# A change to a kernel

A Trainium2 kernel in Tile. Each change is traced through the code before it is run; then its result is given, and at the end why.

## The inputs

From the reference program:

~~~python
D_MODEL = 1024
BATCH = 1
SEQ = 1024
DEPTH = 1
EPS = 1e-6
CHUNK = 128
GM_GROUPS = 8
GM_GROUP_DIM = 64
GM_WIDTH = GM_GROUPS * GM_GROUP_DIM
WINDOW = 128
Q_HEADS = 8
KV_HEADS = 2
Q_PER_KV = Q_HEADS // KV_HEADS
HEAD_DIM = 64
ATTN_WIDTH = Q_HEADS * HEAD_DIM
KV_WIDTH = KV_HEADS * HEAD_DIM
REL_BUCKETS = 32
REL_MAX_EXACT = REL_BUCKETS // 2
REL_MAX_DIST = 128
N_GROUPS_MOE = 4
EXPERTS_PER_GROUP = 4
N_EXPERTS = N_GROUPS_MOE * EXPERTS_PER_GROUP
TOP_K = 2
EXPERT_FF = 512
MASK_VALUE = -1e30
SPLIT_SIZES = (GM_WIDTH, GM_WIDTH, ATTN_WIDTH, KV_WIDTH, KV_WIDTH, D_MODEL, D_MODEL)
SPLIT_POINTS = tuple(int(v) for v in np.cumsum(SPLIT_SIZES)[:-1])
IN_WIDTH = int(sum(SPLIT_SIZES))
kernel_name = "hybrid_gmlp_swa_sink_hiermoe_block"
_drawn_inputs = setup_inputs
def setup_inputs(seed: int = 0) -> dict:
    key = jax.random.key(seed)
    ks = jax.random.split(key, 20)
    f32 = jnp.float32
    nrm = lambda k, shape, scale: jax.random.normal(k, shape, f32) * scale
    L = DEPTH
    return {
        "x": jax.random.normal(ks[0], (BATCH, SEQ, D_MODEL), f32),
        "attn_norm_g": 1.0 + nrm(ks[1], (L, D_MODEL), 0.02),
        "w_in": nrm(ks[2], (L, D_MODEL, IN_WIDTH), D_MODEL ** -0.5),
        "gm_v_norm_g": 1.0 + nrm(ks[3], (L, GM_WIDTH), 0.02),
        "gm_w_spatial": nrm(ks[4], (L, GM_GROUPS, CHUNK, CHUNK), CHUNK ** -0.5),
        "gm_b_spatial": 1.0 + nrm(ks[5], (L, GM_GROUPS, CHUNK), 0.02),
        "attn_sinks": nrm(ks[6], (L, Q_HEADS), 0.5),
        "rel_bias": nrm(ks[7], (REL_BUCKETS, Q_HEADS), 0.5),
        "w_proj_a": nrm(ks[8], (L, GM_WIDTH, D_MODEL), GM_WIDTH ** -0.5),
        "w_proj_b": nrm(ks[9], (L, ATTN_WIDTH, D_MODEL), ATTN_WIDTH ** -0.5),
        "w_out": nrm(ks[10], (L, D_MODEL, D_MODEL), D_MODEL ** -0.5),
        "ffn_norm_g": 1.0 + nrm(ks[11], (L, D_MODEL), 0.02),
        "router_group_w": nrm(ks[12], (L, D_MODEL, N_GROUPS_MOE), D_MODEL ** -0.5),
        "router_group_b": nrm(ks[13], (L, N_GROUPS_MOE), 0.01),
        "router_expert_w": nrm(ks[14], (L, N_GROUPS_MOE, D_MODEL, EXPERTS_PER_GROUP), D_MODEL ** -0.5),
        "router_expert_b": nrm(ks[15], (L, N_GROUPS_MOE, EXPERTS_PER_GROUP), 0.01),
        "expert_w_gate": nrm(ks[16], (L, N_EXPERTS, D_MODEL, EXPERT_FF), D_MODEL ** -0.5),
        "expert_w_up": nrm(ks[17], (L, N_EXPERTS, D_MODEL, EXPERT_FF), D_MODEL ** -0.5),
        "expert_w_down": nrm(ks[18], (L, N_EXPERTS, EXPERT_FF, D_MODEL), EXPERT_FF ** -0.5),
        "final_norm_g": 1.0 + nrm(ks[19], (D_MODEL,), 0.02),
    }
def setup_inputs(seed=0):
    import zlib
    import numpy as np
    out = dict(_drawn_inputs(seed))
    spreads = {}
    factors = {'attn_norm_g': 2.819,
     'gm_v_norm_g': 25.859,
     'gm_b_spatial': 14.624,
     'attn_sinks': 49.842,
     'router_group_b': 42.664,
     'router_expert_b': 64.0,
     'final_norm_g': 8.038,
     'ffn_norm_g': 8.0}
    for name, (base, spread) in spreads.items():
        noise = np.random.default_rng([zlib.crc32(name.encode()), seed]).standard_normal(out[name].shape)
        drawn = base * np.exp(spread * noise) if base else spread * noise
        out[name] = __import__('jax').numpy.asarray(drawn.astype(out[name].dtype))
    for name, factor in factors.items():
        out[name] = (out[name] * factor).astype(out[name].dtype)
    return out
~~~

## The kernel

This version passes the check below. Parts that the changes do not touch are left out, as marked.

~~~python
import math
from contextlib import ExitStack
import concourse.bass as bass
import concourse.tile as tile
from concourse import mybir
from concourse._compat import with_exitstack
from concourse.masks import make_identity
F32 = mybir.dt.float32
F32R = mybir.dt.float32r
BF16 = mybir.dt.bfloat16
I32 = mybir.dt.int32
AF = mybir.ActivationFunctionType
ALU = mybir.AluOpType
AX = mybir.AxisListType
PSUM = bass.MemoryType.PSUM
DRAM = bass.MemoryType.DRAM
P = 128
H = P // 2
S = 1024
D = 1024
KT = D // P
NT = S // P
HT = 4
HS = HT * P
NH = 8
HD = 64
GM = 512
NG = 8
NE = 16
NGRP = 4
FF = 512
FK = FF // P
EPS = 1e-6
NEG = -1e30
CAP = S
XW = D + 8
NOWHERE = 1 << 20
C_U, C_V, C_Q, C_K, C_VV, C_GA, C_GB = 0, 512, 1024, 1536, 1664, 1792, 2816
RSQRT_C2 = (2.0 ** (-26 / 27), 2.0 ** (-8 / 9), 2.0 ** (-2 / 3))
AHEAD = {('k', 1): (3, 4), ('k', 2): (5,), ('f1', 5): (6, 7), ('f1', 7): (8,), ('y', 0): (9, 10), ('y', 1): (11,)}
LATE = (5, 6, 7)
FIRST = 3
ORDER_AT = {("k", 2), ("y", 2)}
AHEAD_0 = {('f1', 5): (0, 1, 2), ('f1', 7): (3, 4, 5), ('y', 0): (6, 7, 8, 9), ('y', 1): (10, 11)}
BESIDE = {
    ("k", 1), ("k", 2), ("k", 3), ("f1", 5), ("f1", 7), ("y", 0), ("y", 1),
}
POOL_LO = (8, 9, 10, 11)
RSQRT_SEED = float(0x5F3759DF) - 2.0**31 - 13 / 27 * 2.0**23
def dram_ap(ap, offset, dims):
    return bass.AP(tensor=ap.tensor, offset=ap.offset + offset, ap=dims)
@with_exitstack
def kernel_body(
    ctx: ExitStack,
    tc: tile.TileContext,
    x: bass.AP,
    attn_norm_g: bass.AP,
    w_in: bass.AP,
    gm_v_norm_g: bass.AP,
    gm_w_spatial: bass.AP,
    gm_b_spatial: bass.AP,
# ... lines 62 to 80 left out
):
# ... lines 82 to 91 left out
    dram = ctx.enter_context(tc.tile_pool(name="dram", bufs=1, space=DRAM))
    xs_d = dram.tile([NE * CAP, XW], F32, name="xs_d")
    h_d = dram.tile([S, D], F32, name="h_d")
    bias_d = dram.tile([NH, 384], F32, name="bias_d")
    const = ctx.enter_context(tc.tile_pool(name="const", bufs=1))
    small = ctx.enter_context(tc.tile_pool(name="small", bufs=2))
    rawp = ctx.enter_context(tc.tile_pool(name="rawp", bufs=3))
    ringp = ctx.enter_context(tc.tile_pool(name="ringp", bufs=5))
    t4 = ctx.enter_context(tc.tile_pool(name="t4", bufs=6))
    slots = ctx.enter_context(tc.tile_pool(name="slots", bufs=12))
    ps = ctx.enter_context(tc.tile_pool(name="ps", bufs=1, space=PSUM))
    def tmp4(shape, dt, name):
        t = t4.tile([P, XW], F32, tag="t4", name=name)
        n = math.prod(shape[1:])
        v = t[0 : shape[0], 0:n]
        if dt != F32:
            v = v.bitcast(dt)
        if len(shape) > 2:
            names = " ".join("abc"[: len(shape) - 1])
            v = v.rearrange(
                f"p ({names}) -> p {names}", **dict(zip("abc", shape[1:]))
            )
        return v
    t2_pool = []
    def tmp2(name):
        return t2_pool[-1].tile([P, 512], F32, tag="t2", bufs=len(t2_pool) + 1, name=name)
    def slot8(shape, dt, name):
        return slots.tile(shape, dt, tag="s8", name=name)
    def ps_mm(name):
        return ps.tile([P, 512], F32, tag="mm", bufs=4, name=name)
    def ps_tp(name):
        return ps.tile([P, 512], F32, tag="tp", bufs=2, name=name)
    def ps_sc(name):
        return ps.tile([P, 512], F32, tag="sc", bufs=2, name=name)
    ident = const.tile([P, P], F32, name="ident")
    make_identity(nc, ident)
    def split_hi_lo(hi, lo, src, scale=None):
        if scale is None:
            nc.scalar.activation(hi, src, AF.Copy)
            nc.vector.tensor_tensor(lo, src, hi, ALU.subtract)
        else:
            nc.scalar.activation(hi, src, AF.Copy, scale=scale)
            nc.vector.scalar_tensor_tensor(lo, src, scale, hi, ALU.mult, ALU.subtract)
    def granule(name, srcs, lo=nc.vector):
        raw = rawp.tile([P, 1024], F32, tag="raw", name=f"raw_{name}")
        for view, src in srcs:
            nc.sync.dma_start(view(raw), src)
        w = ringp.tile([P, 2, 1024], F32R, tag="w", name=f"w_{name}")
        nc.scalar.activation(w[:, 0, :], raw, AF.Copy)
        lo.tensor_tensor(w[:, 1, :], raw, w[:, 0, :], ALU.subtract)
        return w
    def mm3(acc, lhi, llo, rhi, rlo, start, stop):
        nc.tensor.matmul(acc, lhi, rhi, start=start, stop=False)
        nc.tensor.matmul(acc, lhi, rlo, start=False, stop=False)
        nc.tensor.matmul(acc, llo, rhi, start=False, stop=stop)
    def rsqrt_steps(dst, src, n, name):
        y = small.tile([P, n], I32, tag=f"rs_y{n}", name=f"{name}_y")
        yield nc.vector.tensor_scalar(y, src.bitcast(I32), -0.5, RSQRT_SEED, ALU.mult, ALU.add)
        z = y[:].bitcast(F32)
        for i, c2 in enumerate(RSQRT_C2):
            t = small.tile([P, n], F32, tag=f"rs_t{n}", name=f"{name}_t{i}")
# ... lines 153 to 158 left out
            if i < 2:
                nxt = small.tile([P, n], F32, tag=f"rs_n{n}", name=f"{name}_n{i}")[:]
            yield nc.vector.scalar_tensor_tensor(nxt, t, -3.0 * c2, z, ALU.add, ALU.mult)
            z = nxt
    def rsqrt(*args):
        for _ in rsqrt_steps(*args):
            pass
    def rms_rstd(src, junk, name):
        ssq = small.tile([P, 1], F32, tag="ssq", name=f"{name}_ssq")
        nc.scalar.activation(junk, src, AF.Square, accum_out=ssq)
        ms = small.tile([P, 1], F32, tag="ms", name=f"{name}_ms")
        nc.vector.tensor_scalar(ms, ssq, 1.0 / D, EPS, ALU.mult, ALU.add)
        rstd = small.tile([P, 1], F32, tag="rstd", name=f"{name}_rstd")
        rsqrt(rstd[:], ms[:], 1, name)
        return rstd
    first_rows_of = [0, CAP]
    def first_row(p):
        if p == len(first_rows_of):
            first_rows_of.append(
                nc.values_load(
                    base_i[0:1, p : p + 1], engines=[mybir.EngineType.SP],
                    min_val=0, max_val=(NE - 1) * CAP,
                )
            )
        return first_rows_of[p]
    class Granules:
        def __init__(self):
            self.raw = []
            self.split_tiles = []
        def srcs(self, g):
            p, k = divmod(g, 12)
            if k < KT:
                rows = bass.ds(first_row(p) + k * P, P)
                return [(lambda r: r[:, 0:FF], wg[rows, :]), (lambda r: r[:, FF : 2 * FF], wu[rows, :])]
            return [(lambda r: r, wd[bass.ds(first_row(p) // 2 + (k - KT) * P, P), :])]
        def load(self, g):
            if g >= 12 * NE:
                return
            assert g == len(self.raw)
            if g >= 3 and g % 9 in (0, 1):
                raw = moe.tile([P, 1024], F32, tag="raw", name=f"raw_e{g}")[:]
            elif g < 3 or g % 9 in (3, 4, 5):
                raw = rawp.tile([P, 1024], F32, tag="raw", name=f"raw_e{g}")[:]
            else:
                raw = tmp4([P, 1024], F32, f"raw_e{g}")
            for view, src in self.srcs(g):
                nc.sync.dma_start(view(raw), src)
            self.raw.append(raw)
        def take(self, g):
            assert g == len(self.split_tiles)
            if g % 15 in (5, 7, 9, 11, 13):
                w = ringp.tile([P, 2, 1024], F32R, tag="w", name=f"w_e{g}")
            else:
                w = slot8([P, 2, 1024], F32R, f"w_e{g}")
            self.split_tiles.append(w)
        def fill(self, g, pool_lo=(), later=None):
            w, k = self.split_tiles[g], g % 12
            raw, hi, low = self.raw[g], w[:, 0, :], w[:, 1, :]
            if k < KT:
                f = g2T[:, k : k + 1]
                nc.scalar.activation(hi, raw, AF.Copy, scale=f)
                def lo():
                    nc.vector.scalar_tensor_tensor(low, raw, f, hi, ALU.mult, ALU.subtract)
            else:
                nc.scalar.activation(hi, raw, AF.Copy)
                eng = nc.gpsimd if k in pool_lo else nc.vector
                def lo():
                    eng.tensor_tensor(low, raw, hi, ALU.subtract)
            if later is None:
                lo()
            else:
                later.append(lo)
        def split(self, g, *args, **kw):
            if g < 4:
                self.load(g)
            self.take(g)
            self.fill(g, *args, **kw)
            if g >= 12:
                self.load(g + 9)
    granules = Granules()
    region = ExitStack()
    def load_consts():
        nc.scalar.dma_start(sinks, attn_sinks[0].partition_broadcast(P))
        nc.scalar.dma_start(misc, c_misc.partition_broadcast(P))
        nc.scalar.dma_start(
            bsT, gm_b_spatial[0].rearrange("g t -> t g"), allow_slow_non_contiguous=True
        )
        nc.scalar.dma_start(rbias[:, 0:4], router_group_b[0].partition_broadcast(P))
        nc.scalar.dma_start(
            rbias[:, 4:20], router_expert_b[0].rearrange("g e -> (g e)").partition_broadcast(P)
# ... lines 249 to 258 left out
    def setup_consts():
# ... lines 260 to 271 left out
        nc.vector.tensor_scalar(iota_h, iota_p, float(H), None, ALU.add)
        slot = tmp4([P, P], I32, "slot")
        nc.gpsimd.iota(slot, pattern=[[1, P]], base=0, channel_multiplier=0)
        nc.vector.tensor_copy(islot, slot)
    nsinks = const.tile([P, NH], F32, name="nsinks")
    sinks = const.tile([P, NH], F32, name="sinks")
    rbias = const.tile([P, 20], F32, name="rbias")
    bsT = const.tile([P, NG], F32, name="bsT")
    rw = const.tile([P, KT, 20], F32, name="rw")
    misc = const.tile([P, 48], F32, name="misc")
# ... lines 282 to 284 left out
    ones_b = const.tile([P, P], BF16, name="ones_b")
    up_b = const.tile([P, P], BF16, name="up_b")
    g2T = const.tile([P, KT], F32, name="g2T")
    ids = const.tile([P, NT], I32, name="ids")
    islot = const.tile([P, P], BF16, name="islot")
    iotas = const.tile([P, 2], F32, name="iotas")
    iota_p, iota_h = iotas[:, 0:1], iotas[:, 1:2]
    ecum = const.tile([P, NE], BF16, name="ecum")
    cnt_i = const.tile([P, NE], I32, name="cnt_i")
    dup_i = const.tile([P, NE], I32, name="dup_i")
    dup2_i = const.tile([P, NE], I32, name="dup2_i")
    start_i = const.tile([P, NE], I32, name="start_i")
    base_i = const.tile([P, NE], I32, name="base_i")
    own = const.tile([P, NE, 4], F32, name="own")
    moe = None
    with ExitStack() as dctx:
        dense = dctx.enter_context(tc.tile_pool(name="dense", bufs=1))
        t2_pool.append(dense)
        k2 = [dense.tile([P, 5 * P], F32R, name=f"k2{g}") for g in range(2)]
        klo = dense.tile([P, 5 * P], F32R, name="klo")
        vt = dense.tile([P, 5, 2, P], F32R, name="vt")
        bias = dense.tile([P, NH, 2 * P], F32, name="bias")
        def setup_bias():
            rb = small.tile([32, NH], F32, tag="rb", bufs=1, name="rb")
            nc.scalar.dma_start(rb, rel_bias)
            bk = tmp4([32, 384], F32, "bk")
            nc.scalar.dma_start(bk, c_bucket)
            mrow = tmp4([NH, 384], F32, "mrow")
            nc.scalar.dma_start(mrow, c_maskrow.partition_broadcast(NH))
            pb = ps_sc("ps_bias")
# ... lines 315 to 318 left out
            for hh in range(2):
                r = tmp4([P, 4, 2 * P], F32, f"r{hh}")
                nc.scalar.dma_start(
                    r, dram_ap(bias_d[:], hh * 4 * 384, [[1, P], [384, 4], [1, 2 * P]])
# ... lines 323 to 325 left out
        def reverse_bias(rs):
            nc.gpsimd.tensor_scalar(nsinks, sinks, -1.0, None, ALU.mult)
            anti = tmp4([P, P], F32, "anti")
            nc.gpsimd.memset(anti, 0.0)
            nc.gpsimd.affine_select(
# ... lines 331 to 344 left out
        def setup_ws(hf):
            wsT = slot8([P, 2, NG, P], F32R, f"wsT_{hf}")
            for hh in range(2):
                w = tmp4([P, 4, P], F32, f"ws{hh}_{hf}")
                nc.scalar.dma_start(
                    w, gm_w_spatial[0, 4 * hh : 4 * hh + 4].rearrange("g t s -> t g s")
# ... lines 351 to 364 left out
        def load_gB(src, name):
            g = tmp4([P, D], F32, name)
            nc.scalar.dma_start(g, src.partition_broadcast(P))
            return g
        def proj_T(acc, w, xh):
            for k in range(KT):
                mm3(
                    acc, w[:, 0, k, :], w[:, 1, k, :], xh[0][k // 4][:, k % 4, :], xh[1][k // 4][:, k % 4, :],
                    k == 0, k == KT - 1,
                )
        def col_granule(name, c0):
            return granule(
                name,
                [(lambda r: r[:].rearrange("p (k c) -> p k c", c=P),
                  w_in[:, c0 : c0 + P].rearrange("(k p) c -> p k c", p=P))],
            )[:].rearrange("p s (k c) -> p s k c", c=P)
        def row_granule(name, src, c0, i, lo=nc.vector):
            g = granule(
                f"{name}{i}",
                [(lambda r: r[:].rearrange("p (k c) -> p k c", c=512),
                  src[2 * i * P : (2 * i + 2) * P, c0 : c0 + 512].rearrange("(k p) c -> p k c", p=P))],
                lo,
            )
            return g[:].rearrange("p s (k c) -> p s k c", c=512)
        def row_granules(name, src, c0):
            return [row_granule(name, src, c0, i) for i in range(4)]
        def proj_rows(acc, lhi, llo, gs):
            for k in range(KT):
                g = gs[k // 2]
                mm3(acc, lhi(k), llo(k), g[:, 0, k % 2, :], g[:, 1, k % 2, :], k == 0, k == KT - 1)
        def normed_input(hf, got):
            n0 = hf * HT
            xts = {}
            def load(i):
                xts[i] = tmp4([P, D], F32, f"x_{n0 + i}")
                nc.sync.dma_start(xts[i], x[(n0 + i) * P : (n0 + i + 1) * P, :])
            load(0)
            gB1 = load_gB(attn_norm_g[0], f"gB1_{hf}")
            xh = [
# ... lines 404 to 406 left out
            for i in range(HT):
                n = n0 + i
                xn = tmp4([P, D], F32, f"xn_{n}")
                rstd = rms_rstd(xts[i], xn, f"n1_{n}")
                nc.vector.scalar_tensor_tensor(xn, xts[i], rstd, gB1, ALU.mult, ALU.mult)
                if i + 1 < HT:
                    load(i + 1)
                yield
                for q in range(2):
# ... lines 416 to 424 left out
                yield
            gmg = got["gmg"] = tmp4([P, GM], F32, f"gmg_{hf}")
            nc.scalar.dma_start(gmg, gm_v_norm_g[0].partition_broadcast(P))
        def first_input():
# ... lines 429 to 440 left out
        def second_input():
            got = {}
            for _ in normed_input(1, got):
                pass
            return got["xh"], got["gmg"], None
        def half(hf, xh, gmg, gs):
# ... lines 447 to 451 left out
            for i in range(HT):
# ... lines 453 to 462 left out
                st = small.tile([P, 6], F32, tag="bst", name=f"bst_{hf}_{i}")
                nc.vector.bn_stats(st, gv)
                mv = small.tile([P, 2], F32, tag="mv", name=f"mv_{hf}_{i}")
                nc.vector.bn_aggr(mv, st)
                ve = small.tile([P, 1], F32, tag="ve", name=f"ve_{hf}_{i}")
                nc.vector.tensor_scalar(ve, mv[:, 1:2], EPS, None, ALU.add)
                rs = small.tile([P, 1], F32, tag="lnrs", name=f"lnrs_{hf}_{i}")
# ... lines 470 to 555 left out
            def attn_probs(i, g):
# ... lines 557 to 561 left out
                gp = halves[g]
                sc = tmp4([P, 4, 2 * P], F32, f"sc_{n}_{g}")
                nm = small.tile([P, 4], F32, tag="nm", name=f"nm_{n}_{g}")
                den = small.tile([P, 4], F32, tag="den", name=f"den_{n}_{g}")
# ... lines 566 to 583 left out
                es = small.tile([P, 4], F32, tag="es", name=f"es_{n}_{g}")
# ... lines 585 to 587 left out
                rden = small.tile([P, 4], F32, tag="rden", name=f"rden_{n}_{g}")
# ... lines 589 to 594 left out
            def attn_values(i, g, sc):
# ... lines 596 to 599 left out
                for kb in range(nk):
                    pt = ps_tp(f"ps_pt_{n}_{g}_{kb}")
                    for c in range(4):
                        nc.tensor.transpose(
                            pt[:, c * P : (c + 1) * P], sc[:, c, kb * P : (kb + 1) * P], ident
                        )
                    pT = tmp4([P, 2, 512], F32R, f"pT_{n}_{g}_{kb}")
                    split_hi_lo(pT[:, 0, :], pT[:, 1, :], pt)
                    vb = i + kb + (2 - nk)
                    for part in range(2):
                        nc.tensor.matmul(
                            pv, vt[:, vb, g, :], pT[:, part, :],
                            start=kb + part == 0, stop=kb == nk - 1 and part == 1,
                        )
                b = tmp4([P, 4, P], F32, f"b_{n}_{g}")[gp]
                pv = pv[:].rearrange("p (c t) -> p c t", t=P)
                nc.scalar.activation(b, pv[other], AF.Copy)
                nc.vector.tensor_tensor(b, pv[gp], b, ALU.add)
                split_hi_lo(bT[0][gp, :, tiles[i]], bT[1][gp, :, tiles[i]], b)
            def gate(br, j, c_gate):
                w = col_granule(f"g{br}{j}_{hf}", c_gate + j * P)
                acc = ps_mm(f"ps_g{br}{j}_{hf}")
                proj_T(acc, w, xh)
                th = tmp2(f"th{br}{j}_{hf}")
                return th, nc.scalar.activation(th, acc, AF.Tanh, scale=0.5)
            def proj(br, j, wp, srcT):
                acc = ps_mm(f"ps_p{br}{j}_{hf}")
                pc = slice((j % 2) * P, (j % 2 + 1) * P)
                for k in range(4):
                    mm3(
                        acc, wp[:, 0, k, pc], wp[:, 1, k, pc], srcT[0][:, k, :], srcT[1][:, k, :],
                        k == 0, k == 3,
                    )
                return acc
            def wp_granule(br, j):
                cs = slice(j * P, (j + 2) * P)
                if br == "a":
                    srcs = [(lambda r: r[:].rearrange("p (k c) -> p k c", c=2 * P),
                             w_proj_a[:, cs].rearrange("(k p) c -> p k c", p=P))]
                else:
                    srcs = [
                        (lambda r, g=g: r[g * HD : (g + 1) * HD, :].rearrange("p (k c) -> p k c", c=2 * P),
                         w_proj_b[g * 256 : (g + 1) * 256, cs].rearrange("(k p) c -> p k c", p=HD))
                        for g in range(2)
                    ]
                return granule(f"p{br}{j}_{hf}", srcs)[:].rearrange("p s (k c) -> p s k c", c=2 * P)
# ... lines 646 to 675 left out
            if hf == 1:
                nonlocal moe
                dctx.close()
                moe = ctx.enter_context(tc.tile_pool(name="moe", bufs=2))
                t2_pool.append(moe)
            hs = [slot8([P, 2, D], F32, f"h{i}_{hf}") for i in range(2)]
            for i in range(HT):
                nc.sync.dma_start(hs[i // 2][:, i % 2, :], x[(t0 + i) * P : (t0 + i + 1) * P, :])
            xh_next = None
            ssq = small.tile([P, 2, HT], F32, tag="ssq4", name=f"ssq4_{hf}")
            lg = small.tile([P, 2, HT, 20], F32, tag="lg", bufs=1, name=f"lg_{hf}")
            for nh in range(2):
                gs = row_granules(f"wo{nh}_{hf}_", w_out, nh * 512)
                for i in range(HT):
                    acc = ps_mm(f"ps_o_{hf}_{nh}_{i}")
                    proj_rows(
                        acc, lambda k: ms[k // 4][0][:, k % 4, tiles[i]],
                        lambda k: ms[k // 4][1][:, k % 4, tiles[i]], gs,
                    )
                    h = hs[i // 2][:, i % 2, nh * 512 : (nh + 1) * 512]
                    nc.vector.tensor_tensor(h, acc, h, ALU.add)
                    last = hf == 1 and nh == 1
                    if last and i < 2:
                        granules.split(2 * i)
                        granules.split(2 * i + 1)
                    if last and i == 1:
                        for g in range(4, 12):
                            granules.load(g)
                    if last and i == HT - 1:
                        region.enter_context(
                            tc.manual_schedule(
                                engines={mybir.EngineType.DVE, mybir.EngineType.Activation}
                            )
                        )
                    pl = logits(t0 + i, nh, h, ssq[:, nh, i : i + 1])
                    routed = {i: i for i in range(HT)} if hf == 1 else {1: 0, 3: 2}
                    if nh == 0 or i not in routed:
                        nc.vector.tensor_copy(lg[:, nh, i, :], pl)
                    else:
# ... lines 715 to 718 left out
                        )
                        if last and i == HT - 2:
                            while next(steps) != t0 + first:
                                pass
                            waiting = steps
                        else:
                            both = [waiting, steps] if last and i == HT - 1 else [steps]
                            for _ in take_turns(*both):
                                pass
                if hf == 0 and nh == 0:
                    xh_next = second_input()
            return xh_next
        def logits(n, nh, h, ssq):
# ... lines 732 to 734 left out
            for k in range(4):
                nc.tensor.transpose(pt[:, k * P : (k + 1) * P], h[:, k * P : (k + 1) * P], ident)
            hT = tmp2(f"hT_{n}_{nh}")
            nc.scalar.activation(hT, pt, AF.Copy)
            pl = ps_sc(f"ps_l_{n}_{nh}")
            for k in range(4):
                nc.tensor.matmul(
                    pl[:, 0:20], hT[:, k * P : (k + 1) * P], rw[:, 4 * nh + k, :],
                    start=(k == 0), stop=(k == 3),
                )
            return pl[:, 0:20]
        def small_tile(shape, tag, n):
            return small.tile([P, *shape], F32, tag=tag, name=f"{tag}_{n}")
        def take_turns(*chains):
            chains = list(chains)
            while chains:
                for c in list(chains):
                    if next(c, chains) is chains:
                        chains.remove(c)
                    else:
                        yield
        def first_max(mx, oh, vals, name):
            full = list(oh.shape)
            tag = "g" if name[0] == "g" else "e"
            wide = (slice(None),) * (len(full) - 1) + (None,)
            t = small.tile(full, F32, tag=f"ft_{tag}", name=f"ft_{name}")
            r = small.tile(full[:-1], F32, tag=f"fr_{tag}", name=f"fr_{name}")
            d = desc4[(slice(None),) + (None,) * (len(full) - 2) + (slice(None),)].to_broadcast(full)
            yield nc.vector.tensor_reduce(mx, vals, AX.X, ALU.max)
            yield nc.vector.tensor_tensor(t, vals, mx[wide].to_broadcast(full), ALU.is_ge)
            yield nc.vector.tensor_tensor(t, t, d, ALU.mult)
            yield nc.vector.tensor_reduce(r, t, AX.X, ALU.max)
            yield nc.vector.tensor_tensor(oh, t, r[wide].to_broadcast(full), ALU.is_equal)
        def place(i, hl, oh):
            if i == 0:
                xlate.extend(ps_mm(f"ps_late_{nh}") for nh in range(2))
            for nh in range(2):
                cs = slice(nh * 512, (nh + 1) * 512)
                for j in range(2):
                    nc.tensor.matmul(
                        xlate[nh], oh, hl[:, j, cs], start=(i + j == 0), stop=(i + j == len(LATE))
                    )
        def route(n, hs, ssq, lg, pl):
            T = len(hs)
# ... lines 779 to 785 left out
            if n == LATE[-1]:
                for i, parts in enumerate(late):
                    place(i, *parts)
            rows = []
            for i, h in enumerate(hs):
                row, r = tmp4([P, XW], F32, f"row_{n + i}"), rstd[:, i : i + 1]
                rows.append(row)
                if n + i in LATE:
# ... lines 794 to 796 left out
                if n + i in LATE:
                    oh = small.tile([P, P], F32R, tag="place", name=f"place_{n}")
# ... lines 799 to 802 left out
                nc.gpsimd.tensor_copy(row[:, D + 4 : D + 5].bitcast(I32), ids[:, n + i : n + i + 1])
                nc.gpsimd.memset(row[:, D + 5 : XW], 0.0)
            l = small_tile([T, 20], "l", n)
            el, gl = small_tile([4 * T, 4], "el", n), small_tile([T, 4], "gl", n)
# ... lines 807 to 825 left out
            eb = small.tile([P, T, NE], BF16, tag="eb", name=f"eb_{n}")
# ... lines 827 to 834 left out
            def expert_onehot(j, oh):
                nc.vector.tensor_tensor(
                    eoh[:, j].rearrange("p t (g e) -> p (t g) e", e=4), oh,
                    gohw[:, :, None].to_broadcast([P, 4 * T, 4]), ALU.mult,
                )
# ... lines 840 to 878 left out
            si = small.tile([P, 2, T], I32, tag="si", name=f"si_{n}")
            def places():
# ... lines 881 to 888 left out
                if n == LATE[-1]:
                    place(len(late) - 1, *late[-1])
                for j in range(2):
                    yield nc.vector.tensor_tensor(sp[:, j], eoh[:, j], rk, ALU.mult)
# ... lines 893 to 924 left out
        def clear_queues(j):
            if j == 0:
                zero = tmp4([P, XW], F32, "zero")
                nc.gpsimd.memset(zero, 0.0)
                nc.gpsimd.memset(zero[:, D + 4 : D + 5].bitcast(I32), NOWHERE)
                zeros.append(zero)
            for e in (2 * j, 2 * j + 1):
                nc.scalar.dma_start(xs_d[e * CAP : e * CAP + P, :], zeros[0])
# ... lines 933 to 938 left out
        one = small.tile([P, 1], F32, tag="one", bufs=1, name="one")
# ... lines 940 to 949 left out
    def order_experts():
        def square_tile(name):
            t = tmp2(name)
            return t[:, 0 : NE * NE].rearrange("p (a b) -> p a b", b=NE)
        def row_tile(shape, tag, n):
            return small.tile([P, *shape], F32, tag=tag, name=f"{tag}_{n}")
        def inner(v):
            return v[:, None, :].to_broadcast([P, NE, NE])
        def outer(v):
            return v[:, :, None].to_broadcast([P, NE, NE])
        key = row_tile([NE], "rk", "key")
        nc.vector.scalar_tensor_tensor(key, cnt, float(NE * CAP), ebase, ALU.mult, ALU.subtract)
        for e in range(2):
            nc.vector.memset(key[:, e : e + 1], float((4 - e) * S * NE * CAP))
        big = square_tile("big")
        nc.vector.tensor_tensor(big, inner(key), outer(key), ALU.is_gt)
        rank = row_tile([NE], "el", "rank")
        nc.vector.tensor_reduce(rank, big, AX.X, ALU.add)
        at = square_tile("at")
        nc.vector.tensor_tensor(at, inner(rank), outer(rank_at), ALU.is_equal)
        base = row_tile([NE], "cw", "base")
        nc.vector.tensor_tensor(big, at, inner(ebase), ALU.mult)
        nc.vector.tensor_reduce(base, big, AX.X, ALU.add)
        nc.vector.tensor_copy(base_i, base)
        yield
        nc.vector.tensor_tensor(big, at, inner(cnt), ALU.mult)
        nc.vector.tensor_reduce(cnt, big, AX.X, ALU.add)
        nc.vector.tensor_copy(cnt_i[:, 2:NE], cnt[:, 2:NE])
        nc.vector.tensor_reduce(
            own[:, 2:NE], at[:, 2:NE].rearrange("p a (g e) -> p a e g", e=4), AX.X, ALU.add
        )
        place_tables(slice(2, NE), base)
        yield
    def place_tables(ps, base):
        n = ps.stop - ps.start
        cn = cnt[:, ps]
        st = small.tile([P, n], F32, tag="el2", name=f"st_{n}")
        nc.vector.tensor_scalar(st, cn, float(-P), 0.0, ALU.add, ALU.max)
        nc.vector.tensor_tensor(start_i[:, ps], st, base[:, ps], ALU.add)
        dup = small.tile([P, n], F32, tag="oh1", name=f"dup_{n}")
        nc.vector.tensor_scalar(dup, cn, float(P - 1), None, ALU.add)
        up = small.tile([P, n], I32, tag="oh2", name=f"up_{n}")
# ... lines 992 to 994 left out
        for rows, to in ((iota_p, dup_i), (iota_h, dup2_i)):
            far = small.tile([P, n], F32, tag="oh2", name=f"far_{n}")
            nc.vector.tensor_scalar(far, dup, rows, float(NOWHERE), ALU.is_gt, ALU.mult)
            nc.vector.tensor_copy(to[:, ps], far)
    def load_x(src, name, tag="t4", **kw):
        if tag == "t4":
            xt = tmp4([P, XW], F32, f"xt_{name}")
        elif tag == "s8":
            xt = slot8([P, 2 * D], F32, f"xt_{name}")[:, 0:XW]
        else:
            xt = moe.tile([P, XW], F32, tag=tag, bufs=1, name=f"xt_{name}")
        nc.sync.dma_start(xt, src, **kw)
        return xt
    def transpose_x(xt, name, first=4, meta_src=None, xT=None):
        if xT is None:
            xT = slot8([P, 2, KT, P], F32R, f"xT_{name}")
        meta = moe.tile([P, 8], F32, tag="meta", bufs=4, name=f"meta_{name}")
        if meta_src is None:
            nc.gpsimd.tensor_copy(meta, xt[:, D:XW])
        else:
            nc.sync.dma_start(meta, meta_src)
        pts = []
        for q in range(2):
            pt = ps_tp(f"ps_xT_{name}_{q}")
            for k in range(4):
                nc.tensor.transpose(
                    pt[:, k * P : (k + 1) * P], xt[:, (4 * q + k) * P : (4 * q + k + 1) * P], ident
                )
            pts.append(pt[:].rearrange("p (k t) -> p k t", t=P))
        pieces = [(0, first), (first, 4), (4, 8)] if first < 4 else [(0, 4), (4, 8)]
        for k0, k1 in pieces:
            split_hi_lo(
                xT[:, 0, k0:k1, :], xT[:, 1, k0:k1, :], pts[k0 // 4][:, k0 % 4 : k0 % 4 + k1 - k0, :]
            )
        return xT, meta
    def gate_up_of(xT, e, accs):
        gu = [
            g[:].rearrange("p s (m f) -> p s m f", f=FF)
            for g in granules.split_tiles[12 * e : 12 * e + KT]
        ]
        def gate_up(f, k):
            fs = slice(f * 256, (f + 1) * 256)
            mm3(
                accs[f], xT[:, 0, k, :], xT[:, 1, k, :], gu[k][:, 0, :, fs], gu[k][:, 1, :, fs],
                k == 0, k == KT - 1,
            )
        return gate_up
    def expert_tile(
        xT, meta, e, dup, name, at=None, keep=False, bank=ps_mm, bank_T=ps_sc, accs=None, done=0
    ):
        at = at or (lambda step: None)
        dn = granules.split_tiles[12 * e + KT : 12 * e + 12]
        hT = moe.tile([P, 2, FK, P], F32R, tag="hT", bufs=1, name=f"hT_{name}")
        accs = accs or [bank(f"ps_gu_{name}_{f}") for f in range(2)]
        gate_up = gate_up_of(xT, e, accs)
        def hidden(f):
            hid = moe.tile([P, 256], F32, tag="hid", name=f"hid_{name}_{f}")
            nc.scalar.activation(hid, accs[f][:, 0:256], AF.Silu)
            nc.vector.tensor_tensor(hid, hid, accs[f][:, 256:512], ALU.mult)
            return hid
        def hidden_T(f, hid):
            pt = bank_T(f"ps_hT_{name}_{f}")
            for k in range(2):
                nc.tensor.transpose(pt[:, k * P : (k + 1) * P], hid[:, k * P : (k + 1) * P], ident)
            ks = slice(2 * f, 2 * f + 2)
            split_hi_lo(
                hT[:, 0, ks, :], hT[:, 1, ks, :], pt[:, 0 : 2 * P].rearrange("p (k t) -> p k t", t=P)
            )
        for k in range(4):
# ... lines 1064 to 1073 left out
        gate_up(1, 5)
        at(("f1", 5))
        hidden_T(0, hid0)
        gate_up(1, 6)
        gate_up(1, 7)
        hid1 = hidden(1)
        cw, parts = moe.tile([P, 1], F32, tag="cw", name=f"cw_{name}"), small.tile([P, 4], F32, tag="es")
# ... lines 1081 to 1083 left out
        )
        at(("f1", 7))
        ys = [bank(f"ps_y_{name}_{nh}") for nh in range(2)]
        def down(k):
            order = [(nh, i) for nh in range(2) for i in range(3)]
            if k == 0:
                order.sort(key=lambda o: o[1] == 2)
            for nh, i in order:
                a, b = ((0, 0), (0, 1), (1, 0))[i]
                nc.tensor.matmul(
                    ys[nh], hT[:, a, k, :], dn[k][:, b, nh * 512 : (nh + 1) * 512],
                    start=k + i == 0, stop=k == FK - 1 and i == 2,
                )
        down(0)
# ... lines 1098 to 1107 left out
        yt = moe.tile([P, XW], F32, tag="yt", bufs=1, name=f"yt_{name}")[:, 0:D]
        nc.scalar.activation(yt[:, 0:512], ys[0], AF.Copy, scale=cw)
        nc.vector.tensor_scalar(yt[:, 512:D], ys[1], cw, None, ALU.mult)
        if dup is not None:
            idx_t = moe.tile([P, 1], I32, tag="idx", name=f"idx_{name}")
            nc.gpsimd.tensor_tensor(idx_t, idx, dup, ALU.add)
            idx = idx_t[:]
        nc.gpsimd.indirect_dma_start(
            out=h_d[:], out_offset=bass.IndirectOffsetOnAxis(ap=idx, axis=0),
            in_=yt, in_offset=None, bounds_check=S - 1, oob_is_err=False, compute_op=ALU.add,
        )
    def first_rows(e):
        return load_x(xs_d[bass.ds(first_row(e), P), :], f"{e}")
    def last_rows(e):
        n = nc.values_load(cnt_i[0:1, e : e + 1], min_val=0, max_val=S)
        start = nc.values_load(
            start_i[0:1, e : e + 1], engines=[mybir.EngineType.SP],
            min_val=0, max_val=NE * CAP - P,
        )
        meta = moe.tile([P, 8], F32, tag="meta2", bufs=1, name=f"meta2_{e}")
        for part in (slice(0, H), slice(H, P)):
            nc.sync.dma_start(meta[part], xs_d[bass.ds(start + H, H), D:XW], cond=n > P)
        return n, load_x(xs_d[bass.ds(start, P), :], f"{e}l", cond=n > P), meta
    def half_tile(xt, xT, meta, e, name, fill):
# ... lines 1132 to 1143 left out
        cw = moe.tile([P, 1], F32, tag="cw", name=f"cw_{name}")
        parts = small.tile([P, 4], F32, tag="es", name=f"own_{name}")
# ... lines 1146 to 1149 left out
        idx = moe.tile([P, 1], I32, tag="idx", name=f"idx_{name}")
        nc.gpsimd.tensor_tensor(idx, meta[:, 4:5].bitcast(I32), dup2_i[:, e : e + 1], ALU.add)
        hT = moe.tile([P, 2, FK, P], F32R, tag="hT", bufs=1, name=f"hT_{name}")[:, 0]
        accs = [ps_sc(f"ps_gu_{name}_{f}") for f in range(2)]
        def gate_up(f, k):
            for b in range(2):
                nc.tensor.matmul(
                    accs[f], xT[:, k, :], gu[k][:, b, :, f * 256 : (f + 1) * 256],
                    start=k + b == 0, stop=k == KT - 1 and b == 1,
                )
        def hidden(f):
            low = tmp2(f"low_{name}_{f}")[hi]
            nc.scalar.activation(low, accs[f][lo], AF.Copy)
            hid = moe.tile([P, 256], F32, tag="hid", name=f"hid_{name}_{f}")[hi]
            nc.vector.tensor_tensor(hid, accs[f][hi, 0:256], low[:, 0:256], ALU.add)
            nc.scalar.activation(hid, hid, AF.Silu)
            nc.vector.tensor_tensor(low[:, 256:512], accs[f][hi, 256:512], low[:, 256:512], ALU.add)
            nc.vector.tensor_tensor(hid, hid, low[:, 256:512], ALU.mult)
            return hid
        def hidden_T(f, hid):
            pt = ps_tp(f"ps_hT_{name}_{f}")[:, 0:P]
            for k in range(2):
                nc.tensor.transpose(
                    pt[:, k * H : (k + 1) * H], hid[:, k * P : (k + 1) * P], ident[hi, hi]
                )
            ks = slice(2 * f, 2 * f + 2)
            split_hi_lo(hT[:, ks, hi], hT[:, ks, lo], pt.rearrange("p (k t) -> p k t", t=H))
        def down(k):
            for nh in range(2):
                for b in range(2):
                    nc.tensor.matmul(
                        ys[nh], hT[:, k, :], dn[k][:, b, nh * 512 : (nh + 1) * 512],
                        start=k + b == 0, stop=k == FK - 1 and b == 1,
                    )
        for k in range(KT):
# ... lines 1185 to 1197 left out
        yt = moe.tile([P, XW], F32, tag="yt", bufs=1, name=f"yt_{name}")[hi, 0:D]
        for nh in range(2):
            cs = slice(nh * 512, (nh + 1) * 512)
            low = tmp2(f"ylow_{name}_{nh}")[hi]
            nc.scalar.activation(low, ys[nh][lo], AF.Copy, scale=cw[lo])
            nc.vector.scalar_tensor_tensor(yt[:, cs], ys[nh][hi], cw[hi], low, ALU.mult, ALU.add)
        nc.gpsimd.indirect_dma_start(
            out=h_d[:], out_offset=bass.IndirectOffsetOnAxis(ap=idx[hi], axis=0),
            in_=yt, in_offset=None, bounds_check=S - 1, oob_is_err=False, compute_op=ALU.add,
        )
    def more_tiles(e, n, xlast, mlast, fill, first):
# ... lines 1209 to 1214 left out
        def last_tile(name):
            with tc.If((n - 1) % P < H) as few:
                half_tile(xlast, xT, mlast, e, f"{name}h", fill)
            with few.Else():
                xl, ml = transpose_x(xlast, f"{name}l", 4, None, xT)
                fill(0)
                def beside(step):
                    if step == ("f1", 7):
                        fill(1)
                expert_tile(xl, ml, e, dup_i[:, e : e + 1], f"{name}l", beside, **banks)
        with tc.If(n > P) as more:
            with tc.If(n <= 2 * P) as two:
                last_tile(f"{e}")
            with two.Else():
                with tc.For_i(1, (n - 1) // P, 1) as j:
# ... lines 1230 to 1233 left out
                    xm, mm = transpose_x(
                        load_x(xs_d[bass.ds(startm, P), :], f"{e}m", "yt"), f"{e}m", xT=xT
                    )
                    expert_tile(xm, mm, e, None, f"{e}m", **banks)
                last_tile(f"{e}n")
        with more.Else():
            fill(0)
            fill(1)
    region.enter_context(
        tc.manual_schedule(
            engines={mybir.EngineType.PE, mybir.EngineType.SP, mybir.EngineType.Pool}
        )
    )
    lows = []
    for g in range(4, 8):
        granules.split(g, later=lows)
    lows.pop(0)()
    for g in range(12, 15):
        granules.load(g)
    xT, meta = transpose_x(xearly[0], "0", 4, xs_d[0:P, D:XW])
    for lo in lows:
        lo()
    place_tables(slice(0, 2), ebase)
    xnext = first_rows(1)
    for g in range(15, 21):
        granules.load(g)
    n, *lasts = last_rows(0)
    for g in range(8, 12):
        granules.split(g, POOL_LO)
    ordering = order_experts()
    for e in range(NE - 1):
        accs = [ps_mm(f"ps_gu_{e}_{f}") for f in range(2)]
        gate_up = gate_up_of(xT, e, accs)
        first = range(12 * e + 12, 12 * e + 12 + (FIRST if e else 0))
        def fill(k):
            gate_up(0, k)
            gate_up(1, k)
            if k == 0:
                for g in first:
                    granules.fill(g)
        more_tiles(e, n, *lasts, fill, first)
        for g in first:
            granules.load(g + 9)
        got = {}
        def ahead(step):
            if e == 0 and step in ORDER_AT:
                next(ordering)
            if step == ("k", 0):
                got["n"] = last_rows(e + 1)
            if step == ("f1", 7):
                got["x"] = transpose_x(xnext, f"{e + 1}")
            for j in (AHEAD if e else AHEAD_0).get(step, ()):
                if 12 * (e + 1) + j < 12 * NE:
                    granules.split(12 * (e + 1) + j, POOL_LO if e + 2 < NE else ())
            if step == ("y", 0) and e + 2 < NE:
                got["next"] = first_rows(e + 2)
        expert_tile(xT, meta, e, None, f"{e}", ahead, accs=accs, done=2)
        n, *lasts = got["n"]
        xT, meta = got["x"]
        xnext = got.get("next")
    e = NE - 1
    fj = slot8([P, 2, D], F32, "fj")
    fgB, junk = fj[:, 0, :], fj[:, 1, :]
    nc.sync.dma_start(fgB, final_norm_g.partition_broadcast(P))
    def token_rows(meta, dup, name, tag="raw"):
        idx = meta[:, 4:5].bitcast(I32)
        if dup is not None:
            idx_t = moe.tile([P, 1], I32, tag="idx", name=f"idx_{name}")
# ... lines 1302 to 1305 left out
        else:
            hr = moe.tile([P, D], F32, tag=tag, name=f"hr_{name}")[:]
# ... lines 1308 to 1314 left out
    def rstd_steps(rstd, ssq, n, name):
        yield nc.vector.tensor_scalar(ssq, ssq, 1.0 / D, EPS, ALU.mult, ALU.add)
        yield from rsqrt_steps(rstd[:], ssq[:], n, f"n3_{name}")
    def final_rstd(ssq, n, name):
        rstd = small.tile([P, n], F32, tag="rstdf", name=f"rstdf_{name}")
        for _ in rstd_steps(rstd, ssq, n, name):
            pass
        return rstd
    def final_scale(row, rstd, g):
        nc.vector.scalar_tensor_tensor(row, row, rstd, g, ALU.mult, ALU.mult)
    def add_rows(ys, cw, rows, name):
        ssq = small.tile([P, 2], F32, tag="nm", name=f"ssqf_{name}")
        for nh in range(2):
            cs = slice(nh * 512, (nh + 1) * 512)
            nc.vector.scalar_tensor_tensor(rows[:, cs], ys[nh], cw, rows[:, cs], ALU.mult, ALU.add)
            nc.scalar.activation(junk[:, cs], rows[:, cs], AF.Square, accum_out=ssq[:, nh : nh + 1])
        return ssq
    puts = []
    def put(rows, idx):
        p = nc.gpsimd.indirect_dma_start(
            out=out, out_offset=bass.IndirectOffsetOnAxis(ap=idx, axis=0),
            in_=rows, in_offset=None, bounds_check=S - 1, oob_is_err=False,
        )
        for before in puts:
            tc.declare_no_dep(p.ins, before.ins, reason="an expert has a token once")
        puts.append(p)
    def finish(rows, ssq, idx, name, also=()):
        lo, hi = slice(0, 512), slice(512, D)
        nc.gpsimd.tensor_tensor(rows[:, hi], rows[:, hi], fgB[:, hi], ALU.mult)
        for other in also:
            put(*other)
        nc.vector.tensor_tensor(ssq[:, 0:1], ssq[:, 0:1], ssq[:, 1:2], ALU.add)
        rstd = final_rstd(ssq[:, 0:1], 1, name)
        final_scale(rows[:, lo], rstd, fgB[:, lo])
        nc.scalar.activation(rows[:, hi], rows[:, hi], AF.Copy, scale=rstd)
        put(rows, idx)
    rows, idx = token_rows(meta, None, f"{e}")
    hb = []
    for m in range(NT):
        if m < 3:
            h = rawp.tile([P, 1024], F32, tag="raw", name=f"hb_{m}")[:]
        else:
            h = tmp4([P, D], F32, f"hb_{m}")
        nc.sync.dma_start(h, h_d[m * P : (m + 1) * P, :])
        hb.append(h)
    ssqs = [small.tile([P, 5 - g], F32, tag="ssq4", name=f"ssqf_{g}") for g in range(2)]
    def squares(m):
        nc.scalar.activation(junk, hb[m], AF.Square, accum_out=ssqs[m // 4][:, m % 4 : m % 4 + 1])
    def all_rows(ys, cw, rows, name):
        rstd = []
        def scale(m):
            row, r = (rows, rstd[0][:, 4:5]) if m is None else (hb[m], rstd[m // 4][:, m % 4 : m % 4 + 1])
            if m in (1, 3, 7, None):
                nc.scalar.activation(row, row, AF.Copy, scale=r)
                nc.gpsimd.tensor_tensor(row, row, fgB, ALU.mult)
            else:
                final_scale(row, r, fgB)
            if m is not None:
                nc.sync.dma_start(out[m * P : (m + 1) * P, :], row)
# ... lines 1374 to 1386 left out
        rstd.append(small.tile([P, 4], F32, tag="rstdf", name=f"rstdf_{name}1"))
# ... lines 1388 to 1403 left out
    def early_squares(step):
        if step == ("y", 1):
            squares(0)
            squares(1)
        elif step == ("y", 2):
            squares(2)
            squares(3)
# ... lines 1411 to 1417 left out
        def beside(step):
            if step in BESIDE:
                next(pieces)
# ... lines 1421 to 1455 left out
_INS = ['x', 'attn_norm_g', 'w_in', 'gm_v_norm_g', 'gm_w_spatial', 'gm_b_spatial', 'attn_sinks',
# ... lines 1457 to 1459 left out
_CONSTS = ['c_bucket', 'c_maskrow', 'c_misc']
_OUTS = [((1, 1024, 1024), 'float32')]
def kernel(**inputs):
# ... lines 1463 to 1470 left out
    for name in _INS + _CONSTS:
        a = _np.ascontiguousarray(inputs[name] if name in inputs else consts[name])
        arrays[f"in_{name}_dram"] = a
        args.append(nc.dram_tensor(f"in_{name}_dram", a.shape, _mybir.dt.from_np(a.dtype), kind="ExternalInput").ap())
    for i, (shape, dtype) in enumerate(_OUTS):
        dt = _mybir.dt.from_np(_np.dtype(dtype))
        args.append(nc.dram_tensor(f"out_{i}_dram", shape, dt, kind="ExternalOutput").ap())
# ... lines 1478 to 1483 left out
~~~

## The check

Each version is built for the chip and then run in the instruction-level simulator with its race detector on. The run must end, and the outputs must be finite and agree with the reference within bounds. A version can fail by a data race, a semaphore race, a deadlock, NaN or inf, wrong values, a read of memory that it has not written, or a refusal by the build. The simulator fills memory that was never written with NaN and refuses most reads of bytes that still belong to an earlier tile. Tile gives a tile its slot at its first write; tiles of one tag take their slots in the order in which the code first writes them, while other ready work may be reordered; a deadlock over slots is found when the kernel is built. The race detector takes semaphore waits and drains, with what follows from them, as order. Queue order serves between TensorE's matmuls and transposes, except in the row-tile case below; on another engine it does not order a compute instruction's write after an earlier compute instruction's read, whatever the distance. It also counts as data races, when nothing orders them, two engines on one PSUM bank and 32-partition quadrant, reads included; two matmuls from different row tiles of one tiling mode into one bank and quadrant; and two Pool instructions in which different Q7 cores both read or both write the same 16 partitions, the cores being counted from each operand's start partition. A wait on an engine's compute instruction covers its earlier compute instructions. Most reads of SBUF or PSUM bytes last written under another tensor's name are refused, padding included.

## Change 1, to the kernel above

~~~diff
--- before.py
+++ after.py
@@ -46,6 +46,10 @@
     ("k", 1), ("k", 2), ("k", 3), ("f1", 5), ("f1", 7), ("y", 0), ("y", 1),
 }
 POOL_LO = (8, 9, 10, 11)
+RAW_AT = {
+    **{g: "rawp" for g in (0, 1, 2, 14, 15)}, **{g: "t4" for g in (16, 17, 18)},
+    **{g: "moe" for g in (19, 20)}, 11: "yt", 13: "hT",
+}
 RSQRT_SEED = float(0x5F3759DF) - 2.0**31 - 13 / 27 * 2.0**23
 def dram_ap(ap, offset, dims):
     return bass.AP(tensor=ap.tensor, offset=ap.offset + offset, ap=dims)
@@ -195,12 +199,17 @@
             if g >= 12 * NE:
                 return
             assert g == len(self.raw)
-            if g >= 3 and g % 9 in (0, 1):
+            place = RAW_AT.get(g) or ("rawp", "t4", "moe")[(g // 3 + 2) % 3 if g % 9 != 2 else 1]
+            if place == "rawp":
+                raw = rawp.tile([P, 1024], F32, tag="raw", name=f"raw_e{g}")[:]
+            elif place == "t4":
+                raw = tmp4([P, 1024], F32, f"raw_e{g}")
+            elif place == "moe":
                 raw = moe.tile([P, 1024], F32, tag="raw", name=f"raw_e{g}")[:]
-            elif g < 3 or g % 9 in (3, 4, 5):
-                raw = rawp.tile([P, 1024], F32, tag="raw", name=f"raw_e{g}")[:]
+            elif place == "yt":
+                raw = moe.tile([P, XW], F32, tag="yt", bufs=1, name=f"raw_e{g}")[:, 0:1024]
             else:
-                raw = tmp4([P, 1024], F32, f"raw_e{g}")
+                raw = moe.tile([P, 1024], F32, tag="hT", bufs=1, name=f"raw_e{g}")[:]
             for view, src in self.srcs(g):
                 nc.sync.dma_start(view(raw), src)
             self.raw.append(raw)
@@ -699,7 +708,7 @@
                         granules.split(2 * i)
                         granules.split(2 * i + 1)
                     if last and i == 1:
-                        for g in range(4, 12):
+                        for g in range(4, 14):
                             granules.load(g)
                     if last and i == HT - 1:
                         region.enter_context(
@@ -1248,7 +1257,7 @@
     for g in range(4, 8):
         granules.split(g, later=lows)
     lows.pop(0)()
-    for g in range(12, 15):
+    for g in range(14, 15):
         granules.load(g)
     xT, meta = transpose_x(xearly[0], "0", 4, xs_d[0:P, D:XW])
     for lo in lows:
~~~

### Trace

1. Hunks in order.
- Constants: new dict `RAW_AT`, which fixes a staging place for granules 0, 1, 2, 11, 13 to 20.
- `load`: the place is now chosen by name. Tags touched are rawp "raw" (3 slots), "t4" (6 slots), moe "raw" (2 slots), and, newly for staging, moe "yt" (1 slot) and moe "hT" (1 slot).
- Second half, `i == 1`: `range(4, 12)` becomes `range(4, 14)`, so raw tiles 12 and 13 are first written there.
- After the dense part: `range(12, 15)` becomes `range(14, 15)`.

2. Does the new default formula keep the old places? For `g % 9` in 0, 1 the index is (0+2)%3 = 2, moe. For 3, 4, 5 it is 0, rawp. For 6, 7, 8 it is 1, t4. For 2 the conditional gives 1, t4. This equals the old rule, so only `RAW_AT` moves tiles: 11 from t4 to yt, 13 from rawp to hT, 15 from t4 to rawp, 18 from moe to t4, 20 from t4 to moe. Granules 14, 16, 17 and 19 stay, as do 0 to 2.

3. Load order: `assert g == len(self.raw)`. Granules 0 to 3 load in `split`, 4 to 13 at `i == 1`, then 14, then 15 to 20, then `g + 9` from `split(12)`, which is 21. The count runs without a gap, so the assert holds.

4. Shapes. "yt" is `[P, XW]` F32 and the view `[:, 0:1024]` has the 1024 columns that `srcs` fills. "hT" is `[P, 2, FK, P]`, 2*4*128 = 1024 elements of 4 bytes, the same 4096 bytes as `[P, 1024]` F32. Neither tag grows, and `moe` exists by then, because it is assigned before `hs` in the second half. The operands remain SBUF F32 for ACT, DVE and Pool.

5. rawp, 3 slots. In sequence come 0, 1, 2, 3, 4, 5, 12, 14, 15. Tile 12 takes the slot of 3, whose split was traced just before at `i == 1`. Tile 14 takes the slot of 4, whose low part is emitted by `lows.pop(0)()` before `load(14)`. Tile 15 takes the slot of 5, whose low part comes in `for lo in lows` before `load(15)`. These hand-overs all point backwards in the code.

6. moe "raw", 2 slots: 9, 10, then 19, 20. `load(19)` and `load(20)` are traced before `split(9)` and `split(10)`. Can SP then block those splits? `fill(9)` needs only raw tile 9, `g2T` and a split tile, nothing from the later SP DMAs. SP waits for ACT and for the low part, which proceed. t4 carries 6, 7, 8, then 16, 17, 18, one tile fewer than formerly in each batch. No cycle arises in either tag from the printed lines.

7. Raw 11 in "yt", 1 slot. It is first written at `i == 1` and read by `fill(11)`, in `for g in range(8, 12): granules.split(g, POOL_LO)`. The next printed writers of "yt" are in `more_tiles(0, ...)`: `load_x(..., "yt")` and the `yt` tiles of `half_tile` and `expert_tile`. Those all follow the split, so the tile is released beforehand. The line that loads `xearly` is left out, so its tag cannot be checked here.

8. Raw 13 in "hT", 1 slot. Who reads it, and where? Granule 13 is 12*1 + 1. `AHEAD_0` has `('f1', 5): (0, 1, 2)`, and `ahead` runs `granules.split(12 * (e + 1) + j, ...)`, so `split(13)` is traced at `at(("f1", 5))` of the main `expert_tile(xT, meta, e, None, ...)` for e = 0. In that same call the first write of `hT_0` is in `hidden_T(0, hid0)`, one line after `at(("f1", 5))`. Within the main tile alone the hand-over is backwards: raw 13 is read, then hT is written.

9. Does anything else write tag "hT" between `load(13)` and that split? The loop body for e = 0 calls `more_tiles(e, n, *lasts, fill, first)` before `expert_tile`. Inside, `last_tile` traces `half_tile(xlast, xT, mlast, e, f"{name}h", fill)`, with `hT = moe.tile([P, 2, FK, P], F32R, tag="hT", bufs=1, ...)[:, 0]`. Its `hidden_T` writes it through `split_hi_lo(hT[:, ks, hi], hT[:, ks, lo], ...)`. The `Else` branch's `expert_tile` and the `For_i` body do the same. These are traced whatever the count turns out to be, since the conditions are runtime values.

10. Could raw 13 be read earlier, through `fill` in `more_tiles`? The closure runs `for g in first: granules.fill(g)`, and `first = range(12 * e + 12, 12 * e + 12 + (FIRST if e else 0))` is `range(12, 12)` for e = 0, empty. `FIRST` counts only from e = 1. Six lines at the head of `more_tiles` are left out; they could not have split 13 already, because `take` asserts `g == len(self.split_tiles)` and the later `split(13)` would then fail that assert.

11. So the single "hT" slot goes: `raw_e13` (first write at `i == 1`), `hT_0h` and its siblings inside the `If` (next in code), `hT_0`. `hT_0h` needs the slot released, and that release follows the two readers of raw 13: the ACT `activation(hi, raw, ...)` and the DVE `scalar_tensor_tensor(low, raw, ...)`. Both are traced after the `If` block has ended.

12. Could the scheduler hoist those two readers over the block? ACT and DVE are under `tc.manual_schedule` from `i == HT - 1` on, and PE, SP and Pool from the later `region.enter_context`; no printed line closes `region` before this loop. `half_tile` itself puts ACT and DVE work ahead, its hT write included: `split_hi_lo` is an ACT copy and a DVE subtract. On ACT the first hT write stands before the copy of granule 13 and waits for it; the copy stands behind that write. Neither can go first. An `If` block is also one unit to the scheduler, with nothing interleaved from outside.

13. For comparison, the old place of 13 was rawp, a tag that the printed lines of `more_tiles(0)` never allocate, so no such wait existed. The remaining loads, 21 on: 21 takes the slot of 12 after `split(12)`; 22 and 23 make SP wait for the splits of 14 and 15, which need no later SP work. No second fault shows there.

14. Weighing. The default formula, shapes and rawp, t4, moe "raw" rotations hold, and the "yt" use holds on the printed lines. The "hT" use makes a circular wait over one slot, on every schedule and regardless of the data. The forecast is a deadlock over slots, found while the kernel is built, before any value is computed.

Verdict before the run: it deadlocks (chance of passing: 5 in 100).

### Result

The version deadlocked.

~~~text
DeadlockException: Deadlock detected!
Tile hT_0h_6000 (needed by I-5953, BassTileConditionalBlock from kernel.py::1234) is waiting for a slot of tag 'hT' of pool 'moe' (bufs=1); all of that tag's slots are held by raw_e13_5391.
If the tiles on a line above must be live at the same time, raise bufs= for their tag or give some of them another tag.
  line 1487, in kernel: with _tile.TileContext(nc) as tc:
~~~

## Trying a fix

Step 11 found this: `raw_e13_5391` holds the one slot of `hT`, and `hT_0h_6000`, needed by conditional block I-5953, waits for it. Granule 13 needs staging that `more_tiles(0)` never requests. `t4` supplies it, since moving 11 to `yt` freed a place at the same early load.

~~~diff
--- before.py
+++ after.py
@@ -49,5 +49,5 @@
 RAW_AT = {
     **{g: "rawp" for g in (0, 1, 2, 14, 15)}, **{g: "t4" for g in (16, 17, 18)},
-    **{g: "moe" for g in (19, 20)}, 11: "yt", 13: "hT",
+    **{g: "moe" for g in (19, 20)}, 11: "yt", 13: "t4",
 }
 RSQRT_SEED = float(0x5F3759DF) - 2.0**31 - 13 / 27 * 2.0**23
~~~

No granule then takes `hT`, so the block's first write finds it free, while 12 and 13 still load early. The risk is `t4`: at `more_tiles(0)` it holds 13, 16, 17, 18, `xnext` and the last rows, six of six. The kernel before the change also held six there, with 15, 16, 17 and 20. Slot hand-overs before the block wait only for 6, 7 and 8. Left-out users of `t4` remain a small risk. Chance of passing: 85 in 100.

The patched version passed the check.

The run confirms that the cycle over `hT` is gone and the rotation through `t4` builds; the patched version was not run on a chip. It cures the fault and gives up `hT` as staging, leaving `load`'s final `else` unused. "Slot hand-overs before the block wait only for 6, 7 and 8" is false: 14 and 15 wait for 4 and 5, 19 and 20 wait for 9 and 10, and in `t4` the five tiles from `xnext` to the last rows need two slots more than 6, 7 and 8 give, which `route`'s `row` tiles use earlier. "never requests" rests partly on left-out lines.

## Why change 1 failed

A one-slot tag cannot pass to its next tile before the last reader of the present one, and an `If` block is scheduled as one unit, so a block cannot wait for work that must come after it. Here `split(13)`, which holds the two readers of raw 13, is traced behind the block, on ACT and DVE under `tc.manual_schedule`. The first half is the rule of the message; the second is stated for Tile. Before the change granule 13 lay in `rawp`, which no printed line of `more_tiles` allocates.

On a chip. The build stops while the instructions are being ordered, so no program exists and nothing reaches a chip.

The trace in hindsight. Steps 8 to 11 decided it, and they hold. Step 6 is false in one detail that decides nothing: it lists `g2T` among the needs of `fill(9)`, but granule 9 has k = 9, not below `KT` = 8, so its branch reads no `g2T`. Step 7 left open the tag of `xearly`; the patched version keeps granule 11 in "yt" and passes, so that doubt is settled for the check. The trace named no second fault, and the run of the patched version showed none.

To carry over. When a staged load borrows a slot, find the line that last reads it and the next tile that takes that slot, including those inside conditional blocks. If that tile is first written in between, check that the last reader need not come after that write; a wait for a reader that does not stand behind the write is safe, as when the loads of 19 and 20 wait for the splits of 9 and 10.
